# A change to a kernel

A Trainium2 kernel in raw Bass. Each change is traced through the code before it is run; then its result is given, and at the end why.

## The inputs

From the reference program:

~~~python
D_MODEL = 2048
BATCH = 1
SEQ = 512
DEPTH = 1
DEC_BATCH = 8
DEC_SEQ = 8
PAST_LEN = 4096
PAGE_SIZE = 128
D_MIX = D_MODEL
HEAD_DIM = 128
A_WIDTH = D_MIX // 2
A_HEADS = A_WIDTH // HEAD_DIM
B_WIDTH = D_MIX - A_WIDTH
B_GROUPS = B_WIDTH // HEAD_DIM
CHUNK = 128
CONV_W = 3
D_FF = ((8 * D_MODEL) // 3 + 255) // 256 * 256
IN_COLS = 2 * A_WIDTH + 3 * B_WIDTH
EPS = 1e-6
kernel_name = "hybrid_chunk_sgu_shortconv_convffn_step"
_drawn_inputs = setup_inputs
def setup_inputs(seed: int = 0) -> dict:
    key = jax.random.key(seed)
    ks = jax.random.split(key, 24)
    f32 = jnp.float32
    nrm = lambda k, s, sc=1.0: (jax.random.normal(k, s, f32) * sc)
    gain = lambda k, s: 1.0 + 0.1 * jax.random.normal(k, s, f32)
    return {
        "x_prompt": nrm(ks[0], (BATCH, SEQ, D_MODEL)),
        "x_sample": nrm(ks[1], (DEC_BATCH, DEC_SEQ, D_MODEL)),
        "state_conv_mix": nrm(ks[2], (DEPTH, DEC_BATCH, CONV_W - 1, B_WIDTH)),
        "state_conv_ffn": nrm(ks[3], (DEPTH, DEC_BATCH, CONV_W - 1, D_FF)),
        "norm_mix_g": gain(ks[4], (DEPTH, D_MODEL)),
        "w_in": nrm(ks[5], (DEPTH, D_MODEL, IN_COLS), D_MODEL ** -0.5),
        "sgu_norm_g": gain(ks[6], (DEPTH, A_WIDTH)),
        "w_s": nrm(ks[7], (DEPTH, A_HEADS, CHUNK, CHUNK), CHUNK ** -0.5),
        "b_s": gain(ks[8], (DEPTH, A_HEADS, CHUNK)),
        "conv_mix_w": nrm(ks[9], (DEPTH, CONV_W, B_WIDTH), CONV_W ** -0.5),
        "conv_mix_b": nrm(ks[10], (DEPTH, B_WIDTH), 0.01),
        "out_norm_a_g": gain(ks[11], (DEPTH, A_WIDTH)),
        "out_norm_b_g": gain(ks[12], (DEPTH, B_WIDTH)),
        "w_out": nrm(ks[13], (DEPTH, D_MIX, D_MODEL), D_MIX ** -0.5),
        "norm_ffn_g": gain(ks[14], (DEPTH, D_MODEL)),
        "w_gate": nrm(ks[15], (DEPTH, D_MODEL, D_FF), D_MODEL ** -0.5),
        "w_up": nrm(ks[16], (DEPTH, D_MODEL, D_FF), D_MODEL ** -0.5),
        "conv_ffn_w": nrm(ks[17], (DEPTH, CONV_W, D_FF), CONV_W ** -0.5),
        "conv_ffn_b": nrm(ks[18], (DEPTH, D_FF), 0.01),
        "w_down": nrm(ks[19], (DEPTH, D_FF, D_MODEL), D_FF ** -0.5),
        "final_norm_g": gain(ks[20], (D_MODEL,)),
    }
def setup_inputs(seed=0):
    import zlib
    import numpy as np
    out = dict(_drawn_inputs(seed))
    spreads = {}
    factors = {'conv_mix_b': 8.0, 'conv_ffn_b': 8.0}
    for name, (base, spread) in spreads.items():
        noise = np.random.default_rng([zlib.crc32(name.encode()), seed]).standard_normal(out[name].shape)
        drawn = base * np.exp(spread * noise) if base else spread * noise
        out[name] = __import__('jax').numpy.asarray(drawn.astype(out[name].dtype))
    for name, factor in factors.items():
        out[name] = (out[name] * factor).astype(out[name].dtype)
    return out
~~~

## The kernel

This version passes the check below. Parts that the changes do not touch are left out, as marked.

~~~python
from contextlib import ExitStack
import concourse.bass as bass
from concourse import mybir
F32 = mybir.dt.float32
F32R = mybir.dt.float32r
ALU = mybir.AluOpType
ACT = mybir.ActivationFunctionType
ds = bass.ds
P = 128
def build_layer(nc, x_prompt, x_sample, state_conv_mix, state_conv_ffn, norm_mix_g, w_in, sgu_norm_g,
                w_s, b_s, conv_mix_w, conv_mix_b, out_norm_a_g, out_norm_b_g, w_out, norm_ffn_g,
                w_gate, w_up, conv_ffn_w, conv_ffn_b, w_down, final_norm_g,
                y_prompt, y_sample, new_mix_prompt, new_ffn_prompt, new_mix_sample, new_ffn_sample,
                new_chunk_v):
    _, SEQ, DM = x_prompt.shape
    NB, NS, _ = x_sample.shape
    FF = w_gate.shape[2]
    AW = sgu_norm_g.shape[1]
    assert w_s.shape[2] == P and AW % P == 0 and conv_mix_b.shape[1] == AW and DM == 2 * AW
    SAMP = NB * NS
    T = SEQ + SAMP
    HALF = T // 2
    KT = DM // P
    HEADS = AW // P
    TB = SEQ // P
    FT = FF // P
    NBLK = FT // 2
    PK = KT // 2
# ... lines 29 to 31 left out
    ZP = 2 + SEQ + NB * (2 + NS)
    CV = ZP - 2
    ROWS = 2 + 2 * NB
    EPS = 1e-6
    ctx = ExitStack()
    with ctx:
        def psum(name, shape):
            return ctx.enter_context(nc.psum_tensor(name, shape, F32))
        def sem(name):
            return ctx.enter_context(nc.semaphore(name))
# ... lines 42 to 44 left out
        place = [base]
        def sb(name, shape, dt=F32, at=None):
            n = 4
            for s in shape[1:]:
                n *= s
            n = -(-n // 32) * 32
            off = place[0] if at is None else at
            if at is None:
                place[0] += n
                assert place[0] <= base + ARENA, (name, place[0] - base)
            return nc.alloc_sbuf_tensor_at(name, shape, dt, offset=off)
        h_at = place[0]
        h_hi = sb("h_hi", [P, KT, T], F32R)
        h_lo = sb("h_lo", [P, KT, T], F32R)
        X = sb("X", [P, KT, T])
        n_at = place[0]
        x_nat = [sb("x_nat0", [P, DM]), sb("x_nat1", [P, DM])]
        ws_nat = sb("ws_nat", [P, HEADS, P], at=n_at)
        ffn_nat = sb("ffn_nat", [FT, 4 + 2 * NB, P], at=n_at + 4096)
        v_nat = sb("v_nat", [P, 2, TB + 1, P], at=n_at)
        ffn_rows = sb("ffn_rows", [P, ROWS, FT], at=n_at)
# ... lines 66 to 72 stand in the diff
        x_nat.append(sb("x_nat2", [P, DM], at=q_at))
        wsT = sb("wsT", [P, HEADS, P])
        ws_blk = sb("ws_blk", [SAMP, HEADS, NB, NS])
        bias_b = sb("bias_b", [P, HEADS, P])
        act_hi = sb("act_hi", [P, 2, T], F32R, at=q_at)
        act_lo = sb("act_lo", [P, 2, T], F32R, at=q_at + 8 * T)
        out_nat = sb("out_nat", [P, TB + 1, DM], at=h_at)
        scaled = sb("scaled", [P, T])
# ... lines 81 to 87 stand in the diff
        sq_lo = sb("sq_lo", [P, T], F32R, at=sq_at)
        psq = sb("psq", [P, T])
        acc_at = place[0]
        acc = sb("acc", [P, T])
# ... lines 92 to 99 stand in the diff
        place[0] += 64
        ident = sb("ident", [P, P])
        ones_r = sb("ones_r", [P, P], F32R)
        ones = ones_r[:, :].bitcast(F32)
        vec_nat = sb("vec_nat", [P, P])
        mix_rows = sb("mix_rows", [P, ROWS, HEADS])
# ... lines 106 to 114 stand in the diff
        eps_t = small[:, 16:17]
        blk_mask = small[0:SAMP, 24:24 + NB]
        xg_bufs = [scaled, u_gelu, rms, rb]
        fin_g = [scaled, u_gelu]
        fin_sq = [sq, prod]
        G_MIX, G_FFN, G_FIN, G_SGU, G_OUT, MIX_W, MIX_B = 0, 16, 32, 48, 56, 72, 96
        ps = psum("ps", [P, 8, 512])
        def pair(p, half):
            return ps[:, 2 * p + half, 0:HALF]
        T_BANK, SSQ_BANK, MIX_BANK = 4, 5, 6
        t_samp = ps[0:SAMP, 7, 0:128]
        ssq_samp = ps[:, 7, 128:192]
# ... lines 127 to 129 left out
        lo_ready = sem("lo_ready")
        piece_done = sem("piece_done")
        down_done = sem("down_done")
        down_added = sem("down_added")
        xnat_landed = [sem(f"xnat_landed{i}") for i in range(TB + 1)]
        consts_ready = sem("consts_ready")
        gain_landed = sem("gain_landed")
        vecs_landed = sem("vecs_landed")
        late_landed = sem("late_landed")
        vec_t = sem("vec_t")
        vec_ready = sem("vec_ready")
        x_t = sem("x_t")
# ... lines 142 to 149 stand in the diff
        scratch_out = sem("scratch_out")
        resid_in = sem("resid_in")
        ssq_done = sem("ssq_done")
        rms_ready = sem("rms_ready")
        rrms_ready = sem("rrms_ready")
        tile_read = sem("tile_read")
        gelu_done = sem("gelu_done")
        acc_done = sem("acc_done")
        param_t = sem("param_t")
        param_ready = sem("param_ready")
        ws_masked = sem("ws_masked")
        sel_ready = sem("sel_ready")
# ... lines 162 to 210 left out
        def xg_of(kq, n):
            return xg_bufs[kq][:, 0:4 * n].rearrange("p (k t) -> p k t", k=4)
# ... lines 213 to 218 left out
        def _(sp):
            def load(q, c, src, first=False):
                if not first:
                    sp.wait_ge(lo_ready, q - 1)
# ... lines 223 to 226 left out
            def col(w, n, half):
                return w[0][half * PK * P:(half + 1) * PK * P, ds(n * P, P)].rearrange("(k p) c -> p k c", p=P)
            def down(b, d):
                return w_down[0][ds(b * (2 * P), 2 * P), d * 4 * P:(d + 1) * 4 * P].rearrange("(k p) c -> p k c", p=P)
            def tile2(w, n, q, first=False):
                for half in range(2):
                    load(q + half, half, col(w, n, half), first=first)
            sp.dma_start(vec_nat[0:KT, :], norm_mix_g[0].rearrange("(t c) -> t c", c=P)).then_inc(gain_landed, 16)
            for tb in range(TB + 1):
                if tb < TB:
                    sp.dma_start(x_nat[tb][:, :], xp[tb * P:(tb + 1) * P, :]).then_inc(xnat_landed[tb], 16)
                else:
                    sp.dma_start(x_nat[tb][0:SAMP, :], xs).then_inc(xnat_landed[tb], 16)
# ... lines 240 to 248 left out
            with sp.Fori(0, HEADS) as i:
                for s, part in enumerate((4, 3, 2)):
# ... lines 251 to 253 left out
            for c, (w, f) in enumerate(((w_gate, 0), (w_up, 0), (w_gate, 1), (w_up, 1))):
# ... lines 255 to 264 left out
            for n, tb in enumerate((1, 3)):
                sp.wait_ge(out_a, n + 1)
                sp.dma_start(y_prompt[0][tb * P:(tb + 1) * P, :], out_nat[:, tb, :]).then_inc(stored_sp, 16)
            sp.wait_ge(rows_out, 4 * 16)
            sp.wait_ge(v_out[0], 16 * HEADS // 2)
            sp.wait_ge(v_out[1], 16 * HEADS // 2)
            sp.wait_ge(stored_sp, 2 * 16)
            sp.wait_ge(stored, 3 * 16)
        @block.gpsimd
# ... lines 274 to 290 stand in the diff
                    (G_SGU, sgu_norm_g[0], 8), (G_OUT, out_norm_a_g[0], 8), (G_OUT + 8, out_norm_b_g[0], 8),
                    (MIX_B, conv_mix_b[0], 8))
            for at, v, n in rows:
                g.dma_start(vec_nat[at:at + n, :], v.rearrange("(t c) -> t c", c=P)).then_inc(vecs_landed, 16)
            g.dma_start(vec_nat[MIX_W:MIX_W + 24, :],
# ... lines 296 to 311 stand in the diff
            g.dma_start(ffn_nat[:, 4:, :],
                        state_conv_ffn[0].rearrange("b k (t c) -> t (b k) c", c=P)).then_inc(late_landed, 16)
            g.dma_start(bias_b[:, :, :].rearrange("p h i -> p (h i)"),
                        b_s[0].rearrange("h i -> (h i)").rearrange("(a n) -> a n", a=1).broadcast_to([P, HEADS * P])
                        ).then_inc(late_landed, 16)
            pool.wait_ge(xT_copied, 4 * (TB + 1))
            g.dma_start(scratch, X[:, :, :].rearrange("p k t -> p (k t)")).then_inc(scratch_out, 16)
            def square_sum(k, done, count):
                pool.wait_ge(*done)
                g.tensor_tensor(psq[:, :], X[:, ds(k, 1), :].rearrange("p a t -> p (a t)"),
                                X[:, ds(k, 1), :].rearrange("p a t -> p (a t)"), ALU.mult).then_inc(acc_done, 1)
# ... lines 323 to 334 left out
            with pool.Fori(0, HEADS // 2) as i:
                for s in range(2):
                    pool.wait_ge(v_ready, i * 2 + (s + 1))
                    g.dma_start(vc[:, ds(i * (2 * P) + s * P, P)], v_nat[0:SAMP, s, TB, :]).then_inc(v_out[s], 16)
            def conv_pads(k, src):
                pool.wait_ge(conv_done, k)
                g.tensor_copy(zs[:, :, 0:2], src).then_inc(pads_ready, 1)
            def save_rows(k, dst, i):
                pool.wait_ge(z_ready, k + 1)
                g.tensor_copy(dst[:, 0:2, ds(i, 1)].rearrange("p r a -> p (r a)"), zpad[:, SEQ:SEQ + 2])
                g.tensor_copy(dst[:, 2:, ds(i, 1)].rearrange("p (b k) a -> p b (k a)", b=NB),
                              zs[:, :, NS:NS + 2]).then_inc(rows_saved, 1)
            def mix_state(i):
# ... lines 348 to 353 stand in the diff
            with pool.Fori(1, HEADS) as i:
                conv_pads(i, mix_state(i))
                save_rows(i, mix_rows, i)
            for s in range(4):
                pool.wait_ge(ylo_ready, 4 * s + 4)
                g.dma_start(X[:, 4 * s:4 * s + 4, :].rearrange("p k t -> p (k t)"),
                            scratch[:, 4 * s * T:(4 * s + 4) * T]).then_inc(resid_in, 16)
            pool.wait_ge(ssq_done, KT + 2)
            g.memset(acc[:, :], 0.0).then_inc(acc_done, 1)
# ... lines 363 to 365 left out
            with pool.Fori(0, FT) as f:
                conv_pads(f + HEADS, ffn_state(f))
                save_rows(f + HEADS, ffn_rows, f)
            pool.wait_ge(rms_ready, 3 + KT)
# ... lines 370 to 381 left out
            for n, tb in enumerate((0, 2, 4)):
# ... lines 383 to 385 left out
                else:
                    g.dma_start(y_sample.rearrange("b s d -> (b s) d"), out_nat[0:SAMP, tb, :]).then_inc(stored, 16)
        @block.scalar
        def _(act):
            a = nc.scalar
            def split_hi(q, c, free=None):
                if free is not None:
                    act.wait_ge(*free)
                act.wait_ge(raw_landed[c % 2], landed(q, c))
                a.activation(w_hi[:, c % 4], raw[:, c % 2], ACT.Copy).then_inc(hi_ready, 1)
            def landed(q, c):
                return (q - c % 2) * 8 + 16
            def root(n, scale, prev):
                act.wait_ge(ssq_done, n)
                if prev is not None:
                    act.wait_ge(*prev)
                a.activation(rms[:, 0:SEQ], ps[:, SSQ_BANK, :], ACT.Sqrt, bias=eps_t, scale=scale)
                a.activation(rms[:, SEQ:T], ssq_samp, ACT.Sqrt, bias=eps_t, scale=scale).then_inc(rms_ready, 1)
            act.wait_ge(vec_t, 1)
            a.activation(vecs[:, 0:KT], ps[:, 1, 0:KT], ACT.Copy).then_inc(vec_ready, 1)
            def x_hi(u):
                tb, kq = u // 4, u % 4
                n = P if tb < TB else SAMP
# ... lines 409 to 414 stand in the diff
                    u = 4 * tb + kq
                    act.wait_ge(x_t, u + 1)
                    a.activation(X[:, 4 * kq:4 * kq + 4, tb * P:tb * P + n],
                                 ps[:, 4 + kq, 0:4 * n].rearrange("p (k t) -> p k t", k=4),
                                 ACT.Copy).then_inc(xT_copied, 1)
                    if u >= 1:
                        x_hi(u - 1)
# ... lines 422 to 443 stand in the diff
                             ACT.Gelu_apprx_tanh).then_inc(gelu_done, 1)
            def split2_hi(q, c, done):
                for s in range(2):
                    split_hi(q + s, c + s, (piece_done, done + s))
            def split4_hi(q, only=range(4)):
                for c in only:
                    split_hi(q + 4 + c, c, (piece_done, q + (1, 3, 2, 4)[c]))
            split2_hi(4, 0, 1)
# ... lines 452 to 456 left out
            for n in range(2):
                a.activation(wsT[:, 4 * n:4 * n + 4, :].rearrange("p h i -> p (h i)"), ps[:, 4 + n, :],
                             ACT.Copy).then_inc(param_ready, 1)
            a.activation(ffnv[:, 0:11, :].rearrange("p r t -> p (r t)"), ps[:, 6, 0:11 * FT],
                         ACT.Copy).then_inc(param_ready, 1)
            a.activation(ffnv[:, 11:, :].rearrange("p r t -> p (r t)"), ps[:, 7, 0:9 * FT],
                         ACT.Copy).then_inc(param_ready, 1)
# ... lines 464 to 470 left out
            def v_store(i, s):
                act.wait_ge(v_t, i + 1)
                a.activation(v_nat[:, s, 0:TB, :].rearrange("p b d -> p (b d)"), ps[:, T_BANK, :], ACT.Copy)
                a.activation(v_nat[0:SAMP, s, TB, :], t_samp, ACT.Copy).then_inc(v_ready, 1)
            root(2, 1.0 / AW, (rrms_ready, 1))
# ... lines 476 to 481 left out
            root(3, 1.0 / P, (rrms_ready, 2))
# ... lines 483 to 493 left out
            def tap2(k, w, b, prev):
# ... lines 495 to 498 left out
                a.activation(cv[:, :], zpad[:, 2:ZP], ACT.Identity, bias=b, scale=w).then_inc(tap2_done, 1)
# ... lines 500 to 517 left out
            def y_hi(k):
                act.wait_ge(y_ready, k + 1)
                a.activation(h_hi[:, ds(k, 1), :].rearrange("p a t -> p (a t)"),
                             X[:, ds(k, 1), :].rearrange("p a t -> p (a t)"), ACT.Copy).then_inc(yhi_ready, 1)
            act.wait_ge(piece_done, IN_PIECES)
# ... lines 523 to 534 left out
            act.wait_ge(piece_done, GEMM_PIECES)
            def h_hi_k(k):
                act.wait_ge(tile_read, k + (IN_TILES + 1))
                a.activation(h_hi[:, ds(k, 1), :].rearrange("p a t -> p (a t)"),
                             X[:, ds(k, 1), :].rearrange("p a t -> p (a t)"), ACT.Copy,
                             scale=vecs[:, ds(k + G_FFN, 1)]).then_inc(hhi_ready, 1)
# ... lines 541 to 557 left out
            def up(f, s):
                act.wait_ge(act_prod, f + 1)
                a.activation(act_hi[:, s, :], prod[:, :], ACT.Copy).then_inc(acthi_ready, 1)
# ... lines 561 to 566 left out
            def states_out():
# ... lines 568 to 573 left out
                a.activation(mix_stage[:, 1, :], ps[:, 4, 384:512], ACT.Copy).then_inc(rows_staged, 1)
# ... lines 575 to 588 left out
            ffn_block(NBLK - 1, last=True)
            D0 = (NBLK - 1) * 16
            def last_tile(j, s, first):
                act.wait_ge(down_added, j + (D0 + 1))
                xj = X[:, ds(j, 1), :].rearrange("p a t -> p (a t)")
                if not first:
                    act.wait_ge(facc_done, j)
                a.activation(fin_sq[s][:, :], xj, ACT.Square).then_inc(fsq_ready, 1)
                if not first:
                    act.wait_ge(f_t, j - 1)
                a.activation(fin_g[s][:, :], xj, ACT.Copy, scale=vecs[:, ds(j + G_FIN, 1)]).then_inc(fg_ready, 1)
# ... lines 600 to 605 left out
            a.activation(rms_nat[:, 0:TB], ps[:, 0, 0:TB], ACT.Sqrt, bias=eps_t, scale=1.0 / DM)
            a.activation(rms_nat[0:SAMP, TB:TB + 1], ps[0:SAMP, 0, TB:TB + 1], ACT.Sqrt, bias=eps_t[0:SAMP],
                         scale=1.0 / DM).then_inc(frms_ready, 1)
            act.wait_ge(frrms_ready, 1)
            act.wait_ge(f_ready, KT)
            for tb in (1, 3):
                a.activation(out_nat[:, tb, :], out_nat[:, tb, :], ACT.Copy,
                             scale=rms_nat[:, tb:tb + 1]).then_inc(out_a, 1)
        @block.vector
        def _(dve):
# ... lines 616 to 618 left out
            def split_lo(q, c):
                dve.wait_ge(hi_ready, q + 1)
                v.tensor_tensor(w_lo[:, c % 4], raw[:, c % 2], w_hi[:, c % 4].bitcast(F32),
                                ALU.subtract).then_inc(lo_ready, 1)
            def split2_lo(q, c):
                for s in range(2):
                    split_lo(q + s, c + s)
            def times_rb(dst, p, done):
                v.tensor_tensor(dst[:, 0:HALF], pair(p, 0), rb[:, 0:HALF], ALU.mult)
                v.tensor_tensor(dst[:, HALF:T], pair(p, 1), rb[:, HALF:T], ALU.mult).then_inc(done, 1)
            def reciprocal_rms(n, dst):
# ... lines 630 to 674 stand in the diff
                    dve.wait_ge(gelu_done, t)
                times_rb(scaled, s, tile_read)
            for t in range(2):
                v_tile(t, t, first=t == 0)
                split2_lo(2 * t + 4, 2 * t)
            with dve.Fori(1, HEADS // 2) as i:
                for s in range(2):
                    v_tile(i * 2 + s, s)
                    split2_lo(i * 4 + (2 * s + 4), 2 * s)
            dve.wait_ge(corner_done, 1)
            v.tensor_tensor(ws_blk[:, :, :, :],
                            ps[0:SAMP, 4, 0:SAMP].rearrange("p (h a i) -> p h a i", h=HEADS, a=1).broadcast_to([SAMP, HEADS, NB, NS]),
                            blk_mask.rearrange("p (a b c) -> p a b c", a=1, c=1).broadcast_to([SAMP, HEADS, NB, NS]),
                            ALU.mult).then_inc(blk_ready, 1)
            def norm_v(i):
                v.scalar_tensor_tensor(out=vn[:, :], in0=row(X, i), scalar=vecs[:, ds(i + G_SGU, 1)],
                                       in1=rv[:, :], op0=ALU.mult, op1=ALU.mult).then_inc(vn_ready, 1)
            def square_y(n):
                dve.wait_ge(y_raw, n + 1)
                dve.wait_ge(ssq_done, n + 2)
                v.tensor_tensor(sq[:, :], row(X, n), row(X, n), ALU.mult).then_inc(y_sq, 1)
            def split_square(n):
                dve.wait_ge(y_sq, n * 3 + 1)
                v.tensor_copy(sq_hi[:, :], sq[:, :]).then_inc(y_sq, 1)
                dve.wait_ge(y_sq, n * 3 + 2)
                v.tensor_tensor(sq_lo[:, :], sq[:, :], sq_hi[:, :].bitcast(F32), ALU.subtract).then_inc(y_sq, 1)
            def norm_y(n):
                reciprocal_rms_inplace(n)
                v.scalar_tensor_tensor(out=row(X, n), in0=row(X, n), scalar=vecs[:, ds(n + G_OUT, 1)],
                                       in1=rms[:, :], op0=ALU.mult, op1=ALU.mult).then_inc(y_ready, 1)
            def reciprocal_rms_inplace(n):
                reciprocal_rms(n + 3, rms)
                dve.wait_ge(rrms_ready, n + 3)
            def gate_a(i):
                dve.wait_ge(mix_done, i + 1)
                bi = bias_b[:, ds(i, 1), :]
                v.tensor_tensor(prod[:, 0:SEQ].rearrange("p (c t) -> p c t", c=TB),
                                ps[:, MIX_BANK, :].rearrange("p (c t) -> p c t", c=TB),
                                bi.broadcast_to([P, TB, P]), ALU.add)
                v.tensor_tensor(samp8(prod[:, SEQ:T]), samp8(mix_samp),
                                bias_b[:, ds(i, 1), 0:NS].broadcast_to([P, NB, NS]), ALU.add).then_inc(mix_read, 1)
                dve.wait_ge(mix_read, i + 1)
                dve.wait_ge(gelu_done, i + (HEADS + 1))
                v.tensor_tensor(row(X, i), prod[:, :], u_gelu[:, :], ALU.mult).then_inc(y_raw, 1)
                square_y(i)
            dve.wait_ge(rms_ready, 2)
            v.reciprocal(rv[:, :], rms[:, :]).then_inc(rrms_ready, 1)
            dve.wait_ge(rrms_ready, 2)
            dve.wait_ge(ones_ready, 1)
            dve.wait_ge(late_landed, 5 * 16)
            norm_v(0)
            def u_tile(i, s):
                dve.wait_ge(piece_done, i * 2 + (2 * HEADS + 2))
# ... lines 728 to 764 left out
            def conv_taps(k, w1, w0):
                dve.wait_ge(tap2_done, k + 1)
                v.scalar_tensor_tensor(out=cv[:, :], in0=zpad[:, 1:ZP - 1], scalar=w1, in1=cv[:, :],
                                       op0=ALU.mult, op1=ALU.add).then_inc(tap1_done, 1)
                dve.wait_ge(tap1_done, k + 1)
                v.scalar_tensor_tensor(out=cv[:, :], in0=zpad[:, 0:ZP - 2], scalar=w0, in1=cv[:, :],
                                       op0=ALU.mult, op1=ALU.add).then_inc(conv_done, 1)
            def y_lo(k):
                dve.wait_ge(yhi_ready, k + 1)
                v.tensor_tensor(row(h_lo, k), row(X, k), row(h_hi, k).bitcast(F32), ALU.subtract).then_inc(ylo_ready, 1)
            def group_b(i, first, c, last=False):
                t = i * 3 + 2 * HEADS
                q = t * 2
                dve.wait_ge(piece_done, q + 2)
# ... lines 779 to 783 left out
                dve.wait_ge(piece_done, q + 4)
# ... lines 785 to 791 left out
                v.tensor_tensor(zs[:, :, 2:], samp8(prod[:, SEQ:T]), samp8(scaled[:, SEQ:T]),
                                ALU.mult).then_inc(z_ready, 1)
# ... lines 794 to 797 left out
                dve.wait_ge(piece_done, q + 6)
# ... lines 799 to 807 left out
                v.tensor_tensor(samp8(yi[:, SEQ:T]), samp8(prod[:, SEQ:T]), conv_samp(cv), ALU.mult).then_inc(y_raw, 1)
# ... lines 809 to 827 left out
            def w_out_tile(m, s, done=None):
                dve.wait_ge(piece_done, m * 2 + (IN_PIECES + 2) if done is None else done)
                xm = row(X, m)
                v.tensor_tensor(xm[:, 0:HALF], xm[:, 0:HALF], pair(s, 0), ALU.add)
                v.tensor_tensor(xm[:, HALF:T], xm[:, HALF:T], pair(s, 1), ALU.add).then_inc(tile_read, 1)
# ... lines 833 to 846 left out
            def h_lo_k(k):
                dve.wait_ge(hhi_ready, k + 1)
                v.scalar_tensor_tensor(out=row(h_lo, k), in0=row(X, k), scalar=vecs[:, ds(k + G_FFN, 1)],
                                       in1=row(h_hi, k).bitcast(F32), op0=ALU.mult,
                                       op1=ALU.subtract).then_inc(hlo_ready, 1)
# ... lines 852 to 857 left out
            dve.wait_ge(rrms_ready, 3 + KT)
            def gate_in(f, p, done):
                dve.wait_ge(piece_done, done)
# ... lines 861 to 864 left out
                v.tensor_tensor(zs[:, :, 2:], samp8(ps[:, 2 * p + 1, n:HALF]), samp8(rb[:, SEQ:T]),
                                ALU.mult).then_inc(z_ready, 1)
            def gate_conv(f):
                conv_taps(f + HEADS, ffnv[:, 1, ds(f, 1)], ffnv[:, 0, ds(f, 1)])
            def up_in(f, p, done, s, first=False):
                dve.wait_ge(piece_done, done)
# ... lines 871 to 876 left out
                v.tensor_tensor(samp8(prod[:, SEQ:T]), samp8(scaled[:, SEQ:T]), conv_samp(gate_act),
                                ALU.mult).then_inc(act_prod, 1)
                dve.wait_ge(acthi_ready, f + 1)
                v.tensor_tensor(act_lo[:, s, :], prod[:, :], act_hi[:, s, :].bitcast(F32),
                                ALU.subtract).then_inc(act_ready, 1)
            def down_add(j, p, done):
                dve.wait_ge(down_done, done)
                v.tensor_tensor(X[:, j, 0:HALF], X[:, j, 0:HALF], pair(p, 0), ALU.add)
                v.tensor_tensor(X[:, j, HALF:T], X[:, j, HALF:T], pair(p, 1), ALU.add).then_inc(down_added, 1)
# ... lines 886 to 917 left out
            dve.wait_ge(piece_done, blk_p(NBLK))
            def out_store(j, s):
# ... lines 920 to 922 left out
                v.tensor_copy(out_nat[0:SAMP, TB, j * P:(j + 1) * P], ps[0:SAMP, 5 + 2 * s, 0:P]).then_inc(f_ready, 1)
# ... lines 924 to 933 left out
            v.reciprocal(rms_nat[:, 0:TB], rms_nat[:, 0:TB])
            v.reciprocal(rms_nat[0:SAMP, TB:TB + 1], rms_nat[0:SAMP, TB:TB + 1]).then_inc(frrms_ready, 1)
            dve.wait_ge(frrms_ready, 1)
            dve.wait_ge(f_ready, KT)
            for tb in (0, 2, 4):
                n = P if tb < TB else SAMP
                v.tensor_scalar(out_nat[0:n, tb, :], out_nat[0:n, tb, :], rms_nat[0:n, tb:tb + 1], None,
                                ALU.mult).then_inc(out_d, 1)
        @block.tensor
        def _(pe):
            te = nc.tensor
            def three(out, whi, wlo, xhi, xlo, start, stop):
                te.matmul(out, whi, xhi, start=start, stop=False)
                te.matmul(out, whi, xlo, start=False, stop=False)
                return te.matmul(out, wlo, xhi, start=False, stop=stop)
            def gemm(q, c, p, q1=None, mid=None, q3=None):
                for half in range(2):
                    cols = slice(half * HALF, (half + 1) * HALF)
                    for s in range(2):
                        if half == 0:
                            pe.wait_ge(lo_ready, q + s + 1)
                        for k in range(PK):
                            kk = s * PK + k
                            last = three(pair(p, half), w_hi[:, (c + s) % 4, k, :], w_lo[:, (c + s) % 4, k, :],
                                         h_hi[:, kk, cols], h_lo[:, kk, cols], kk == 0, kk == KT - 1)
                        if half == 1:
                            last.then_inc(piece_done, 1)
                        hook = (q1, mid, q3, None)[2 * half + s]
                        if hook is not None:
                            hook()
            def gemm2_by_k(q, ready, after):
                for kk in range(KT):
                    s, k = kk // PK, kk % PK
                    pe.wait_ge(ready, kk + 1)
                    for tile in range(2):
                        c = 2 * tile + s
                        if k == 0:
                            pe.wait_ge(lo_ready, q + c + 1)
                        for half in range(2):
                            cols = slice(half * HALF, (half + 1) * HALF)
                            last = three(pair(tile, half), w_hi[:, c, k, :], w_lo[:, c, k, :],
                                         h_hi[:, kk, cols], h_lo[:, kk, cols], kk == 0, kk == KT - 1)
                        if k == PK - 1:
                            last.then_inc(piece_done, 1)
                    if kk in after:
                        after[kk]()
# ... lines 980 to 986 stand in the diff
                n = P if tb < TB else SAMP
                pe.wait_ge(xnat_landed[tb], 16)
                for kq in range(4):
# ... lines 990 to 995 stand in the diff
                    last.then_inc(x_t, 1)
# ... lines 997 to 1005 stand in the diff
                    te.matmul(ps[:, SSQ_BANK, tb * P:(tb + 1) * P], ones[:, :], sq[:, tb * P:(tb + 1) * P],
                              start=True, stop=True)
                te.matmul(ssq_samp, ones[0:SAMP, :], sq[0:SAMP, SEQ:T], start=True, stop=True).then_inc(ssq_done, 1)
            def params_t():
                pe.wait_ge(late_landed, 5 * 16)
                pe.wait_ge(rms_ready, 1)
                for h in range(HEADS):
                    te.transpose(ps[:, 4 + h // 4, (h % 4) * P:(h % 4 + 1) * P], ws_nat[:, h, :], ident[:, :])
                for r in range(4 + 2 * NB):
                    b, c = (6, r) if r < 11 else (7, r - 11)
                    last = te.transpose(ps[:, b, c * FT:(c + 1) * FT], ffn_nat[:, r, :], ident[0:FT, 0:FT])
                last.then_inc(param_t, 1)
            def corner():
                pe.wait_ge(ws_masked, 1)
                pe.wait_ge(sel_ready, 1)
                pe.wait_ge(param_ready, 4)
# ... lines 1022 to 1032 stand in the diff
            with pe.Fori(2, HEADS // 2) as i:
                for s in range(2):
                    pe.wait_ge(tile_read, i * 2 + (s - 1))
                    gemm(i * 4 + 2 * s, 2 * s, s)
            def v_transposes(i, first=False):
                pe.wait_ge(vn_ready, i + 1)
                if not first:
                    pe.wait_ge(v_ready, i)
                    pe.wait_ge(mix_read, i)
                for b in range(TB):
                    te.transpose(ps[:, T_BANK, b * P:(b + 1) * P], vn[:, b * P:(b + 1) * P], ident[:, :])
                te.transpose(t_samp, vn[:, SEQ:T], ident[:, :]).then_inc(v_t, 1)
            def mix(i, s, roots):
                pe.wait_ge(v_ready, i + 1)
                pe.wait_ge(rms_ready, roots)
# ... lines 1048 to 1050 left out
                te.matmul(mix_samp, v_nat[0:SAMP, s, TB, :],
                          ws_blk[:, ds(i, 1), :, :].rearrange("p a b i -> p (a b i)"),
                          start=True, stop=True).then_inc(mix_done, 1)
            def y_ssq(n):
                pe.wait_ge(y_sq, n * 3 + 3)
                pe.wait_ge(rms_ready, n + 2)
                pe.wait_ge(ones_ready, 1)
                for cols, out in ((slice(0, SEQ), ps[:, SSQ_BANK, :]), (slice(SEQ, T), ssq_samp)):
                    te.matmul(out, ones_r[:, :], sq_hi[:, cols], start=True, stop=False)
                    last = te.matmul(out, ones_r[:, :], sq_lo[:, cols], start=False, stop=True)
                last.then_inc(ssq_done, 1)
# ... lines 1062 to 1066 left out
            gemm(q0, 0, 0, mid=v_ssq)
# ... lines 1068 to 1070 left out
            gemm(q0 + 2, 2, 1, q3=lambda: mix(0, 0, 2))
# ... lines 1072 to 1104 left out
            def x_ssq():
                pe.wait_ge(acc_done, 2 * HEADS + 2 + 2 * KT)
                pe.wait_ge(rms_ready, KT + 2)
                ssq(acc)
            def down_tile(slot, jj, p, ks=(0, 1)):
                for half in range(2):
                    cols = slice(half * HALF, (half + 1) * HALF)
                    for k in ks:
                        last = three(pair(p, half), w_hi[:, slot, 4 * k + jj, :], w_lo[:, slot, 4 * k + jj, :],
                                     act_hi[:, k, cols], act_lo[:, k, cols], k == 0, k == 1)
                if ks[-1] == 1:
                    last.then_inc(down_done, 1)
# ... lines 1117 to 1119 left out
            pe.wait_ge(rms_ready, KT + 3)
            gemm(g0 + 4, 0, 2)
            gemm(g0 + 6, 2, 3)
            def ffn_block(b, first, before_last=None):
# ... lines 1124 to 1127 left out
                for j in range(16):
                    if j % 4 == 0:
                        pe.wait_ge(lo_ready, q + 3 + j // 4)
# ... lines 1131 to 1147 left out
            def states_t():
                pe.wait_ge(rows_saved, HEADS + FT)
                pe.wait_ge(up_read, FT - 1)
                pe.wait_ge(z_ready, HEADS + FT)
# ... lines 1152 to 1154 left out
                te.transpose(ps[:, 4, 384:512], mix_rows[:, 2:, :].rearrange("p r t -> p (r t)"),
                             ident[:, :]).then_inc(rows_t, 1)
# ... lines 1157 to 1161 left out
            pe.wait_ge(lo_ready, blk_q(NBLK) + 1)
            pe.wait_ge(rows_staged, 1)
            pe.wait_ge(up_read, FT)
            for j in range(4):
                down_tile(0, j, j, ks=(0,))
            pe.wait_ge(act_ready, FT)
            for j in range(4):
                down_tile(0, j, j, ks=(1,))
            def out_t(j):
# ... lines 1171 to 1178 left out
                te.transpose(ps[0:SAMP, 5 + 2 * s, 0:P], fin_g[s][:, SEQ:T], ident[:, :]).then_inc(f_t, 1)
            for j in range(4, 16):
                if j % 4 == 0:
                    pe.wait_ge(lo_ready, blk_q(NBLK) + j // 4 + 1)
# ... lines 1183 to 1193 left out
            for tb in range(TB + 1):
                n = P if tb < TB else SAMP
                last = te.matmul(ps[0:n, 0, tb:tb + 1], acc[:, tb * P:tb * P + n], ones[:, 0:1], start=True, stop=True)
            last.then_inc(fssq_done, 1)
# ... lines 1198 to 1202 left out
def kernel(**inputs):
# ... lines 1204 to 1209 left out
    for name in _INS:
        a = _np.ascontiguousarray(inputs[name])
        arrays[f"in_{name}_dram"] = a
        args.append(nc.dram_tensor(f"in_{name}_dram", a.shape, _mybir.dt.from_np(a.dtype), kind="ExternalInput").ap())
    for i, shape in enumerate(_OUTS):
        args.append(nc.dram_tensor(f"out_{i}_dram", shape, F32, kind="ExternalOutput").ap())
# ... lines 1216 to 1218 left out
~~~

## The check

Each version is built for the chip and then run in the instruction-level simulator with its race detector on. The run must end, and the outputs must be finite and agree with the reference within bounds. A version can fail by a data race, a semaphore race, a deadlock, NaN or inf, wrong values, a read of memory that it has not written, or a refusal by the build. The simulator fills memory that was never written with NaN and refuses most reads of bytes that still belong to an earlier tile. The race detector takes semaphore waits and drains, with what follows from them, as order. Queue order serves between TensorE's matmuls and transposes, except in the row-tile case below; on another engine it does not order a compute instruction's write after an earlier compute instruction's read, whatever the distance. It also counts as data races, when nothing orders them, two engines on one PSUM bank and 32-partition quadrant, reads included; two matmuls from different row tiles of one tiling mode into one bank and quadrant; and two Pool instructions in which different Q7 cores both read or both write the same 16 partitions, the cores being counted from each operand's start partition. A wait on an engine's compute instruction covers its earlier compute instructions. Most reads of SBUF or PSUM bytes last written under another tensor's name are refused, padding included.

## Change 1, to the kernel above

~~~diff
--- before.py
+++ after.py
@@ -66,7 +66,6 @@
         ffn_stage = sb("ffn_stage", [FT, ROWS, P], at=n_at + 4096)
         mix_stage = sb("mix_stage", [P, 2, P], at=n_at + 14336)
         raw = sb("raw", [P, 2, PK, P])
-        w_at = place[0]
         w_hi = sb("w_hi", [P, 4, PK, P], F32R)
         w_lo = sb("w_lo", [P, 4, PK, P], F32R)
         q_at = place[0]
@@ -81,7 +80,6 @@
         u_gelu = sb("u_gelu", [P, T])
         prod_at = place[0]
         x_nat.append(sb("x_nat3", [P, DM], at=prod_at))
-        x_nat.append(sb("x_nat4", [P, DM], at=w_at + 2 * PK * P * 4))
         prod = sb("prod", [P, T])
         sq_at = place[0]
         sq = sb("sq", [P, T])
@@ -92,8 +90,10 @@
         sq_hi = sb("sq_hi", [P, T], F32R, at=acc_at)
         rms = sb("rms", [P, T])
         rb = sb("rb", [P, T])
+        zpad_at = place[0]
         zpad = sb("zpad", [P, ZP])
         cv = sb("cv", [P, CV])
+        ffnv = sb("ffnv", [P, 4 + 2 * NB, FT])
         vn_at = place[0]
         vn = sb("vn", [P, T])
         gate_act = sb("gate_act", [P, CV], at=vn_at)
@@ -106,9 +106,9 @@
         vecs = sb("vecs", [P, 104])
         mixst_nat = sb("mixst_nat", [P, P])
         mixst = sb("mixst", [P, 2 * NB, HEADS])
-        ffnv = sb("ffnv", [P, 4 + 2 * NB, FT])
         small = sb("small", [P, 32])
         sel = sb("sel", [P, NB, NS])
+        x_nat.append(sb("x_nat4", [P, DM], at=zpad_at))
         rv = psq
         ssq_nat = small[:, 0:TB + 1]
         rms_nat = small[:, 8:8 + TB + 1]
@@ -142,8 +142,8 @@
         xT_copied = sem("xT_copied")
         xg_ready = sem("xg_ready")
         xhi_ready = sem("xhi_ready")
-        xlo_pool = sem("xlo_pool")
-        xlo_dve = sem("xlo_dve")
+        xlo_ready = sem("xlo_ready")
+        nat_ready = sem("nat_ready")
         ones_ready = sem("ones_ready")
         ssqn_ready = sem("ssqn_ready")
         diag_ready = sem("diag_ready")
@@ -274,17 +274,16 @@
         def _(pool):
             g = nc.gpsimd
             g.memset(ident[:, :], 0.0).then_inc(consts_ready, 1)
-            g.memset(vn[:, 0:P], 1.0).then_inc(consts_ready, 1)
+            g.memset(mix_rows[:, :, :].rearrange("p r t -> p (r t)"), 1.0).then_inc(consts_ready, 1)
             g.memset(small[:, :], EPS).then_inc(consts_ready, 1)
-            g.memset(zpad[:, :], 0.0).then_inc(consts_ready, 1)
-            pool.wait_ge(consts_ready, 4)
+            pool.wait_ge(consts_ready, 3)
             g.affine_select(out=ident[:, :], in_=ident[:, :], compare_op=ALU.not_equal, fill=1.0, base=0,
                             pattern=[[-1, P]], channel_multiplier=1).then_inc(consts_ready, 1)
             g.memset(blk_mask, 1.0).then_inc(consts_ready, 1)
-            pool.wait_ge(consts_ready, 6)
+            pool.wait_ge(consts_ready, 5)
             g.affine_select(out=blk_mask, in_=blk_mask, compare_op=ALU.is_ge, fill=0.0, base=0,
                             pattern=[[-NS, NB]], channel_multiplier=1).then_inc(consts_ready, 1)
-            pool.wait_ge(consts_ready, 7)
+            pool.wait_ge(consts_ready, 6)
             g.affine_select(out=blk_mask, in_=blk_mask, compare_op=ALU.is_ge, fill=0.0, base=NS - 1,
                             pattern=[[NS, NB]], channel_multiplier=-1).then_inc(consts_ready, 1)
             rows = ((G_FFN, norm_ffn_g[0], 16), (G_FIN, final_norm_g, 16),
@@ -296,16 +295,10 @@
                         conv_mix_w[0].rearrange("k (t c) -> (k t) c", c=P)).then_inc(vecs_landed, 16)
             g.dma_start(mixst_nat[:, :],
                         state_conv_mix[0].rearrange("b k (t c) -> (b k t) c", c=P)).then_inc(vecs_landed, 16)
-            for tb in range(TB + 1):
-                n = P if tb < TB else SAMP
-                for kq in range(2):
-                    pool.wait_ge(xhi_ready, 4 * tb + kq + 1)
-                    g.tensor_tensor(h_lo[:, 4 * kq:4 * kq + 4, tb * P:tb * P + n], xg_of(kq, n),
-                                    h_hi[:, 4 * kq:4 * kq + 4, tb * P:tb * P + n].bitcast(F32),
-                                    ALU.subtract).then_inc(xlo_pool, 1)
             pool.wait_ge(x_t, 4 * (TB + 1))
             pool.wait_ge(ssqn_ready, TB + 1)
             g.memset(acc[:, :], 0.0).then_inc(acc_done, 1)
+            g.memset(zpad[:, :], 0.0).then_inc(consts_ready, 1)
             g.dma_start(ws_nat[:, :, :], w_s[0].rearrange("h i j -> i h j")).then_inc(late_landed, 16)
             g.dma_start(ffn_nat[:, 0:3, :], conv_ffn_w[0].rearrange("k (t c) -> t k c", c=P)).then_inc(late_landed, 16)
             g.dma_start(ffn_nat[:, 3, :], conv_ffn_b[0].rearrange("(t c) -> t c", c=P)).then_inc(late_landed, 16)
@@ -348,6 +341,7 @@
                 return mixst[:, :, ds(i, 1)].rearrange("p (b k) a -> p b (k a)", b=NB)
             def ffn_state(f):
                 return ffnv[:, 4:, ds(f, 1)].rearrange("p (b k) a -> p b (k a)", b=NB)
+            pool.wait_ge(consts_ready, 8)
             pool.wait_ge(vec_ready, 3)
             g.tensor_copy(zs[:, :, 0:2], mix_state(0)).then_inc(pads_ready, 1)
             save_rows(0, mix_rows, 0)
@@ -409,6 +403,12 @@
                 act.wait_ge(xg_ready, u + 1)
                 a.activation(h_hi[:, 4 * kq:4 * kq + 4, tb * P:tb * P + n], xg_of(kq, n),
                              ACT.Copy).then_inc(xhi_ready, 1)
+            def x_square(tb):
+                n = P if tb < TB else SAMP
+                act.wait_ge(x_t, 4 * tb + 4)
+                a.activation(x_nat[tb][0:n, :], x_nat[tb][0:n, :], ACT.Square,
+                             accum_out=ssq_nat[0:n, tb:tb + 1]).then_inc(ssqn_ready, 1)
+            act.wait_ge(consts_ready, 3)
             for tb in range(TB + 1):
                 n = P if tb < TB else SAMP
                 for kq in range(4):
@@ -422,22 +422,25 @@
                 if tb == 1:
                     for c in range(2):
                         split_hi(c, c)
+                elif tb == 2:
+                    for c in range(2, 4):
+                        split_hi(c, c)
+                elif tb == 3:
+                    x_square(0)
+                    x_square(1)
             x_hi(4 * TB + 3)
+            for tb in range(2, TB + 1):
+                x_square(tb)
+            act.wait_ge(ssqn_ready, TB + 1)
+            a.activation(rms_nat, ssq_nat, ACT.Sqrt, bias=eps_t, scale=1.0 / DM).then_inc(nat_ready, 1)
             act.wait_ge(vec_t, 2)
             a.activation(vecs[:, KT:], ps[:, 2, KT:104], ACT.Copy).then_inc(vec_ready, 1)
             a.activation(mixst[:, :, :].rearrange("p r t -> p (r t)"), ps[:, 2, 128:256],
                          ACT.Copy).then_inc(vec_ready, 1)
-            act.wait_ge(xT_copied, 4 * (TB + 1))
-            for order, tb in enumerate((TB, *range(TB))):
-                n = P if tb < TB else SAMP
-                if order >= 1:
-                    act.wait_ge(ssqn_ready, order)
-                a.activation(ps[0:n, 4:8, :].rearrange("p a b -> p (a b)"), x_nat[tb][0:n, :], ACT.Square,
-                             accum_out=ssq_nat[0:n, tb:tb + 1]).then_inc(ssqn_ready, 1)
-                if order == 1:
-                    for c in range(2, 4):
-                        split_hi(c, c)
-            root(1, 1.0 / DM, None)
+            act.wait_ge(ssq_done, 1)
+            act.wait_ge(xlo_ready, 4 * (TB + 1))
+            a.activation(rb[:, 0:SEQ], ps[:, SSQ_BANK, :], ACT.Copy)
+            a.activation(rb[:, SEQ:T], ssq_samp, ACT.Copy).then_inc(rms_ready, 1)
             def gelu_v(i, t):
                 act.wait_ge(tile_read, t + 1)
                 a.activation(X[:, ds(i, 1), :].rearrange("p a t -> p (a t)"), scaled[:, :],
@@ -630,45 +633,42 @@
                 dve.wait_ge(rms_ready, n)
                 v.reciprocal(dst[:, :], rms[:, :]).then_inc(rrms_ready, 1)
             dve.wait_ge(consts_ready, 2)
-            v.tensor_copy(ones_r[:, :], vn[:, 0:P]).then_inc(ones_ready, 1)
+            v.tensor_copy(ones_r[:, :], mix_rows[:, :, :].rearrange("p r t -> p (r t)")[:, 0:P]).then_inc(ones_ready, 1)
             def x_lo(u):
                 tb, kq = u // 4, u % 4
                 n = P if tb < TB else SAMP
                 at = (slice(None), slice(4 * kq, 4 * kq + 4), slice(tb * P, tb * P + n))
                 dve.wait_ge(xhi_ready, u + 1)
-                v.tensor_tensor(h_lo[at], xg_of(kq, n), h_hi[at].bitcast(F32), ALU.subtract).then_inc(xlo_dve, 1)
+                v.tensor_tensor(h_lo[at], xg_of(kq, n), h_hi[at].bitcast(F32), ALU.subtract).then_inc(xlo_ready, 1)
             dve.wait_ge(vec_ready, 1)
             for tb in range(TB + 1):
                 n = P if tb < TB else SAMP
                 for kq in range(4):
                     u = 4 * tb + kq
-                    dve.wait_ge(xT_copied, u + 1)
+                    dve.wait_ge(x_t, u + 1)
                     if tb >= 1:
-                        if kq < 2:
-                            dve.wait_ge(xlo_pool, 2 * (tb - 1) + kq + 1)
-                        elif kq == 2:
-                            x_lo(u - 4)
-                            x_lo(u - 3)
-                            dve.wait_ge(xlo_dve, 2 * tb)
+                        dve.wait_ge(xlo_ready, u - 3)
                     gain = vecs[:, G_MIX + 4 * kq:G_MIX + 4 * kq + 4].rearrange("p (k a) -> p k a", a=1).broadcast_to([P, 4, n])
-                    v.tensor_tensor(xg_of(kq, n), X[:, 4 * kq:4 * kq + 4, tb * P:tb * P + n], gain,
+                    v.tensor_tensor(xg_of(kq, n), ps[:, 4 + kq, 0:4 * n].rearrange("p (k t) -> p k t", k=4), gain,
                                     ALU.mult).then_inc(xg_ready, 1)
+                    if u >= 1:
+                        x_lo(u - 1)
                 if tb == 1:
                     split2_lo(0, 0)
-            for u in (4 * TB + 2, 4 * TB + 3):
-                x_lo(u)
-            split2_lo(2, 2)
-            dve.wait_ge(ssqn_ready, TB + 1)
-            dve.wait_ge(consts_ready, 8)
+                elif tb == 2:
+                    split2_lo(2, 2)
+            x_lo(4 * TB + 3)
+            dve.wait_ge(consts_ready, 7)
+            v.tensor_copy(sel[:, :, :], ident[:, 0:NS].rearrange("p (a j) -> p a j", a=1).broadcast_to([P, NB, NS])
+                          ).then_inc(sel_ready, 1)
+            dve.wait_ge(nat_ready, 1)
+            v.reciprocal(rms_nat, rms_nat).then_inc(rrms_ready, 1)
+            dve.wait_ge(rrms_ready, 1)
             for tb in range(TB + 1):
                 n = P if tb < TB else SAMP
-                d = v.tensor_scalar(sq[0:n, tb * P:tb * P + n], ident[0:n, 0:n], ssq_nat[0:n, tb:tb + 1], None, ALU.mult)
+                d = v.tensor_scalar(sq[0:n, tb * P:tb * P + n], ident[0:n, 0:n], rms_nat[0:n, tb:tb + 1], None, ALU.mult)
             d.then_inc(diag_ready, 1)
-            v.tensor_copy(sel[:, :, :], ident[:, 0:NS].rearrange("p (a j) -> p a j", a=1).broadcast_to([P, NB, NS])
-                          ).then_inc(sel_ready, 1)
-            reciprocal_rms(1, rb)
-            dve.wait_ge(rrms_ready, 1)
-            dve.wait_ge(xlo_pool, 2 * (TB + 1))
+            dve.wait_ge(rms_ready, 1)
             def v_tile(t, s, first=False):
                 dve.wait_ge(piece_done, t * 2 + 2)
                 if not first:
@@ -980,7 +980,7 @@
             def ssq(src):
                 te.matmul(ps[:, SSQ_BANK, :], ones[:, :], src[:, 0:SEQ], start=True, stop=True)
                 te.matmul(ssq_samp, ones[:, :], src[:, SEQ:T], start=True, stop=True).then_inc(ssq_done, 1)
-            pe.wait_ge(consts_ready, 5)
+            pe.wait_ge(consts_ready, 4)
             pe.wait_ge(gain_landed, 16)
             te.transpose(ps[:, 1, 0:KT], vec_nat[0:KT, :], ident[0:KT, 0:KT]).then_inc(vec_t, 1)
             for tb in range(TB + 1):
@@ -990,6 +990,7 @@
                     u = 4 * tb + kq
                     if tb >= 1:
                         pe.wait_ge(xT_copied, u - 3)
+                        pe.wait_ge(xg_ready, u - 3)
                     for k in range(4):
                         last = te.transpose(ps[:, 4 + kq, k * n:(k + 1) * n],
                                             x_nat[tb][0:n, (4 * kq + k) * P:(4 * kq + k + 1) * P], ident[0:n, 0:n])
@@ -997,9 +998,6 @@
             pe.wait_ge(vecs_landed, 8 * 16)
             te.transpose(ps[:, 2, 0:104], vec_nat[0:104, :], ident[0:104, 0:104])
             te.transpose(ps[:, 2, 128:256], mixst_nat[:, :], ident[:, :]).then_inc(vec_t, 1)
-            def rest_of_x():
-                pe.wait_ge(xlo_pool, 2 * (TB + 1))
-                pe.wait_ge(xlo_dve, 2 * (TB + 1))
             def spread_x_ssq():
                 pe.wait_ge(diag_ready, 1)
                 for tb in range(TB):
@@ -1022,11 +1020,25 @@
                 te.matmul(ps[0:SAMP, 4, 0:SAMP], sel[:, :, :].rearrange("p b j -> p (b j)"), wsT[:, :, 0:NS],
                           start=True, stop=True).then_inc(corner_done, 1)
             assert HALF <= 3 * P
-            pe.wait_ge(xlo_pool, 2 * 3)
-            pe.wait_ge(xlo_dve, 2 * 3)
-            gemm(0, 0, 0, mid=rest_of_x)
-            pe.wait_ge(vec_ready, 3)
-            gemm(2, 2, 1, q1=spread_x_ssq, q3=params_t)
+            for half in range(2):
+                cols = slice(half * HALF, (half + 1) * HALF)
+                pe.wait_ge(xlo_ready, 4 * 3 if half == 0 else 4 * (TB + 1))
+                for tile in range(2):
+                    if half == 0 and tile == 1:
+                        pe.wait_ge(vec_ready, 3)
+                    for s in range(2):
+                        c = 2 * tile + s
+                        if half == 0:
+                            pe.wait_ge(lo_ready, c + 1)
+                        for k in range(PK):
+                            kk = s * PK + k
+                            last = three(pair(tile, half), w_hi[:, c, k, :], w_lo[:, c, k, :],
+                                         h_hi[:, kk, cols], h_lo[:, kk, cols], kk == 0, kk == KT - 1)
+                        if half == 1:
+                            last.then_inc(piece_done, 1)
+                    if half == 1 and tile == 0:
+                        spread_x_ssq()
+            params_t()
             for t in (2, 3):
                 pe.wait_ge(tile_read, t - 1)
                 gemm(2 * t, 2 * t, t % 2, mid=corner if t == 3 else None)
~~~

### Trace

1. Hunks in the diff's order.
- `w_at` is removed and `x_nat4` leaves the `w_hi` region.
- `zpad_at` is added; `ffnv` moves behind `cv`; `x_nat4` is now `at=zpad_at`.
- Semaphores: `xlo_pool` and `xlo_dve` become `xlo_ready`; `nat_ready` is new.
- Pool: the ones source is `mix_rows`; the `zpad` memset moves later; the `consts_ready` counts shift; the pool half of the h_lo work is removed; `wait_ge(consts_ready, 8)` is added.
- ACT: `x_square` works in place on `x_nat`; slots 2 and 3 are split at tb 2; the root is taken on `rms_nat`; `rb` is copied from SSQ_BANK.
- DVE: the gain multiply reads `ps[:, 4 + kq]` instead of `X`, waiting on `x_t`; `x_lo` takes all pieces; the reciprocal is taken on `rms_nat`.
- PE: waits on `consts_ready` 4 and `xg_ready`; `rest_of_x` goes; the first two tiles are interleaved by half; `params_t` follows them.

2. Sizes: T = 576, TB = 4, SAMP = 64, FT = 44, ROWS = 18, ZP = 594, CV = 592. Does `x_nat4`, 8192 bytes from `zpad_at`, reach `vn`? `zpad` takes 2376, rounded to 2400; `cv` takes 2368; `ffnv` takes 20·44·4 = 3520. The sum is 8288, so `x_nat4` ends 96 bytes short of `vn`. The append order still makes it index 4. Only `ffnv` changes place, so the arena total stays the same.

3. Who writes the aliased bytes, and when? SP loads `x_nat[4][0:SAMP]`; PE reads it; ACT squares it in place after `act.wait_ge(x_t, 4 * tb + 4)`. Pool memsets `zpad` whole only after `pool.wait_ge(ssqn_ready, TB + 1)`. The `ffnv` copies wait for parameters from `params_t`, which has `pe.wait_ge(rms_ready, 1)`, and ACT raises that after the squares. Both copies, rows 0:11 and 11:20, fill `ffnv`. `cv` is written in full by `tap2`. No stale name is read there.

4. Do the `consts_ready` counts agree? The memsets of `ident`, `mix_rows` and `small` give 3; the ident select 4; the `blk_mask` memset 5; its two selects 6 and 7; `zpad` 8. PE waits for 4 (ident ready), DVE for 7, Pool for 8, ACT for 3 before it uses `small`. The counts match. `mix_rows` holds 18·8 = 144 ones per partition, and 128 of them are copied to `ones_r`. The first `save_rows` into it waits for `z_ready`, a later DVE instruction, so the read is covered.

5. The gain multiply has a new operand. Is it legal? VectorE may read PSUM, and only one input comes from it; the other is `vecs` in SBUF. The Trainium skill's PSUM page allows one PSUM tensor input. The form is legal.

6. Is that read ordered against the other reader of the bank? ACT runs, for u = 4·tb + kq, `act.wait_ge(x_t, u + 1)` and then copies `ps[:, 4 + kq, 0:4 * n]` into `X`. DVE runs `dve.wait_ge(x_t, u + 1)`, `wait_ge(xlo_ready, u - 3)` for tb ≥ 1, and then multiplies from the same `ps[:, 4 + kq, 0:4 * n]`.
- u = 0: both engines read bank 4 on all 128 partitions. DVE has `vec_ready` 1, which ACT raises before copy(0), and `x_t` 1. ACT has `x_t` 1 and nothing from DVE. Nothing puts copy(0) before or after the multiply.
- u = 1: ACT does copy(1) and only then x_hi(0), which waits for `xg_ready` 1, that is multiply(0). DVE does multiply(1) after x_lo's predecessors; its `x_t` 2 is again the release for both. Bank 5 is read by both.

7. Could the pipeline order them indirectly in a middle trip, u = 9 (tb 2, kq 1)? Before multiply(9), DVE has issued x_lo(7), which waits for `xhi_ready` 8, and x_hi(7) stands in ACT's iteration 8, before copy(9). So DVE's chain covers ACT only through x_hi(7). ACT's chain before copy(9) includes x_hi(7), which needs `xg_ready` 8, so it covers multiply(7) only. Neither covers the other's access at 9. At u = 19, with n = 64, the same relation holds for bank 7. The removed `dve.wait_ge(xT_copied, u + 1)` was used when DVE read `X`; no replacement waits for the copy.

8. Do the new PE waits help? `xT_copied` u − 3 and `xg_ready` u − 3 keep PE from overwriting the bank before both readers of u − 4 are done. They order PE against each reader and leave the two readers unordered with each other. The check counts two engines on one bank and quadrant as a race, reads included. The PSUM page says ScalarE-read with VectorE-read on one bank and quadrant raised PSUM_COLLISION on every execute measured, and colliding readers mostly got wrong data. This is a fault at u = 0.

9. Does anything stop earlier, or hang? At tb = 1 ACT splits slots 0 and 1, and DVE follows with `split2_lo(0, 0)`. At tb = 2 the splits of slots 2 and 3 wait for loads released by `lo_ready` 1 and 2, which DVE has raised by then. The SP lines that issue those loads are left out. `x_square` needs only `x_t`. Then `nat_ready` leads to the reciprocal, `diag_ready`, `spread_x_ssq`, `ssq_done`, and the `rb` copy at `rms_ready` 1. PE does half 0 of both tiles first, with `lo_ready` up to 4 and `vec_ready` 3; ACT raises the latter without PE's GEMM. No cycle shows.

10. Is the root right? `ssq_nat` column 4 has rows 64 to 127 still at EPS from the memset, so the root over 128 rows is finite and written. The diagonal uses n rows. Summing the diagonal against ones spreads 1/rms into `SSQ_BANK`, and the `rb` copy needs no reciprocal. `rb` is also `xg_bufs[3]`; the copy waits for `xlo_ready` 20, after its last reader. The values hold.

11. Is the interleaved GEMM sound? Half 0 is columns 0 to 287, within blocks 0 to 2, so `xlo_ready` 12 suffices; half 1 waits for 20. Each half's chain has its own bank through `pair`. `piece_done` rises in order 1 to 4. `spread_x_ssq` writes banks 5 and 7, whose readers finished before `xlo_ready` 20: that covers the multiplies, and through x_hi the copies up to 19, since copy(19) precedes x_hi(19). This closes.

12. Weighing: space, aliases, counts and the root close. The ACT copy and the DVE gain multiply both start on the same `x_t` value and read the same bank and all four quadrants, from the first piece on, with no wait between them on any schedule. The forecast is a data race as a PSUM bank conflict, met at the first transposed piece of x.

Verdict before the run: it fails with a data race (chance of passing: 4 in 100).

### Result

The version failed with a data race.

~~~text
PsumBankConflict: PSUM bank conflict (core 0): Activation READ(ps) and the earlier DVE READ(ps) both use PSUM bank 4, partitions 0-31, and nothing orders them: the earlier instruction is DVE instruction #2 and engine Activation is only synchronized with DVE instructions through #0.
Prior Instruction I-1708 : DVE TensorTensor wait:S[x_t]>=1 out=[dt.float32@scaled_70_set:[[576, 128], [1, 512]]] in=[dt.float32@ps_set+2048:[[4096, 128], [1, 512]], dt.float32@vecs_90_set:[[104, 128], [1, 4], [0, 128]]] op=AluOpType.mult  update:S[xg_ready]++1
Current Instruction I-658 : ACT Activation wait:S[x_t]>=1 out=[dt.float32@X_51_set:[[9216, 128], [576, 4], [1, 128]]] in=[dt.float32@ps_set+2048:[[4096, 128], [1, 512]], 0, 1, 0] func=ActivationFunctionType.Copy  update:S[xT_copied]++1
~~~

## Trying a fix

Steps 6 to 8 found it: prior I-1708 is the DVE gain multiply, current I-658 the Activation copy, both released by `x_t` 1 onto bank 4. A repair can order the two readers; restoring the `xT_copied` wait does so without delaying ACT.

~~~diff
--- before.py
+++ after.py
@@ -646,5 +646,5 @@
                 for kq in range(4):
                     u = 4 * tb + kq
-                    dve.wait_ge(x_t, u + 1)
+                    dve.wait_ge(xT_copied, u + 1)
                     if tb >= 1:
                         dve.wait_ge(xlo_ready, u - 3)
~~~

Each multiply now follows the copy of its own piece, and that copy follows the transpose. Across reuse of a bank, PE's `xg_ready` wait puts the next transpose, and so the next copy, after the multiply. No cycle arises, since copy(u) precedes x_hi(u-1), and no count or address moves. The remaining risk is a hidden fault in the late `zpad` memset or the in-place squares; their printed waits appear to close. Chance of passing: 85 in 100.

The patched version passed the check.

The run confirms that the restored `xT_copied` wait puts each multiply behind the copy of its piece, a real order and so a cure; it was not run on a chip. The PSUM operand stays, the overlap of a piece's copy with its own multiply goes. An `xg_ready` wait of u + 1 before ACT's copy is another place. "without delaying ACT" is untested: `x_hi(u - 1)` still waits for the multiply, which may now start later.

## Why change 1 failed

The deciding rule is in the check: two engines on one PSUM bank and quadrant need an order between them, reads included. In the kernel before the change, DVE had no PSUM read here: it read `X` and waited for the copy.

A chip would be harmed if the reads overlap, by the PSUM-page measurement that step 8 cites.

The trace in hindsight. Step 6 decided it, and the message confirms its pair at u = 0. Step 7's middle trip holds on recount: before the pair at 9, DVE covers ACT through x_hi(7), and ACT covers DVE through multiply(7). The sum in step 2, 8288 against 8192 with 96 bytes to spare, also holds. Step 2's "Only `ffnv` changes place" is false as written: `x_nat4` moves too, and the tensors from `vn` up to the old place of `ffnv` shift by its 3520 bytes; the arena total does stay the same. Step 8 counts `xT_copied` u − 3 among the new PE waits, but the diff adds only the `xg_ready` wait; what the step concludes from the two is right. Step 9 leaned on SP load lines that are left out. The patched version keeps the new buffer places, the `consts_ready` counts, the `rms_nat` root and the interleaved GEMM, so its pass in the simulator bears out the closures of steps 2 to 4 and 9 to 11. Step 11's cover of copy(19) stands there too, since copy(19) still precedes x_hi(19). No second fault was named, and none showed.

To carry over. When an engine's input moves from an SBUF copy to the PSUM source of that copy, check that, where two engines now read that bank and quadrant, they are ordered with each other, since waits that keep the next TensorE write behind both do not order them.
